# A change to a kernel

A Trainium2 kernel in Tile. Each change is traced through the code before it is run; then its result is given, and at the end why.

## The inputs

From the reference program:

~~~python
D_MODEL = 1024
BATCH = 1
SEQ = 512
DEPTH = 1
HEAD_DIM = 64
N_SB = 4
N_MOBA = 4
N_FOX = 4
N_DSA = 4
BRANCH_W = 4 * HEAD_DIM
N_BRANCH = 4
Q_BLOCK = 128
MOBA_BLOCK = 256
MOBA_TOPK = 3
MOBA_Q_CHUNK = 32
DSA_TOPK = 256
IDX_HEADS = 8
IDX_DIM = 32
T5_BUCKETS = 32
T5_MAX_DIST = 128
D_FF = 2816
CONV_W = 3
RMS_EPS = 1e-6
NEG_BIG = -1e30
IN_SIZES = (
    [BRANCH_W] * 3
    + [BRANCH_W] * 3
    + [BRANCH_W] * 3 + [N_FOX]
    + [BRANCH_W, HEAD_DIM, HEAD_DIM]
    + [IDX_HEADS * IDX_DIM, IDX_DIM, IDX_HEADS]
)
P_IN = int(sum(IN_SIZES))
IN_SPLITS = tuple(int(v) for v in np.cumsum(IN_SIZES)[:-1])
DEPTH_2 = 2
MIX_WIDTH = D_MODEL
N_GROUPS = 4
GROUP_WIDTH = MIX_WIDTH // N_GROUPS
EPS = 1e-6
ROPE_THETA = 10000.0
MLA_HEADS = 4
MLA_NOPE = 64
MLA_ROPE = 32
MLA_V = GROUP_WIDTH // MLA_HEADS
MLA_Q_LORA = 256
MLA_KV_LORA = 128
ATTN_BLOCK = 128
SG_HEADS = 4
SG_CHUNK = 128
SG_HALF = GROUP_WIDTH
HG_HEADS = 4
HG_KEY = 128
HG_VAL = GROUP_WIDTH // HG_HEADS
RET_QK = 64
def setup_inputs(seed=0):
    out = dict(first_inputs(seed))
    for name, value in second_inputs(seed + 1).items():
        if name != "x":
            out[name + "_2"] = value
    return out
def setup_inputs(seed=0):
    import zlib
    import numpy as np
    out = dict(_drawn_inputs(seed))
    spreads = {}
    factors = {}
    for name, (base, spread) in spreads.items():
        noise = np.random.default_rng([zlib.crc32(name.encode()), seed]).standard_normal(out[name].shape)
        drawn = base * np.exp(spread * noise) if base else spread * noise
        out[name] = __import__('jax').numpy.asarray(drawn.astype(out[name].dtype))
    for name, factor in factors.items():
        out[name] = (out[name] * factor).astype(out[name].dtype)
    return out
~~~

## The kernel

This version passes the check below. Parts that the changes do not touch are left out, as marked.

~~~python
import math
from contextlib import ExitStack, contextmanager
import numpy as np
import concourse.bass as bass
import concourse.tile as tile
from concourse import mybir
from concourse.bass import AP
F32 = mybir.dt.float32
F32R = mybir.dt.float32r
BF16 = mybir.dt.bfloat16
I32 = mybir.dt.int32
U32 = mybir.dt.uint32
# ... lines 13 to 15 left out
P = 128
T = 512
NT = 4
# ... lines 19 to 24 left out
def shape_constants():
# ... lines 26 to 34 left out
    def rotation(n, base, width):
        half = n // 2
        m = np.zeros((P, width), f)
        for b in range(0, width, n):
            for j in range(half):
                m[base + b + half + j, b + j] = -1
                m[base + b + j, b + half + j] = 1
        return m
    restart = np.ones((P, 2, T), f)
    restart[:, 0, ::64] = 0
    restart[:, 1, ::128] = 0
    c["restart"] = restart.reshape(P, 2 * T)
# ... lines 47 to 54 left out
    for w in (1, 2, 4, 8, 16, 32, 64):
        s, t = i[:, None], i[None, :]
        t = t[:, t[0] % (2 * w) >= w]
        masks.append(((s // (2 * w) == t // (2 * w)) & (s % (2 * w) < w)).astype(f))
    c["levels"] = np.concatenate(masks, 1)
    lg = np.log1p(-np.power(2.0, -(5.0 + np.arange(4))))
    rel = np.arange(T)[None, :] - i[:, None]
# ... lines 62 to 73 left out
    sel = np.zeros((4, 512), f)
    for h in range(4):
        sel[h, h * 128:(h + 1) * 128] = -1
# ... lines 77 to 88 stand in the diff
class Net:
    def __init__(self, ctx, tc, a):
        self.tc, self.nc, self.a = tc, tc.nc, a
        nc = tc.nc
        pool = lambda **k: ctx.enter_context(tc.tile_pool(**k))
# ... lines 94 to 110 stand in the diff
        self.ones = cp.tile([P, 1], F32, name="ones")
        nc.vector.memset(self.ones, 1.0)
        self.mhalf = cp.tile([P, 16], F32, name="mhalf")
        nc.vector.memset(self.mhalf, -0.5)
        self.halfpi = cp.tile([P, 1], F32, name="halfpi")
        nc.vector.memset(self.halfpi, math.pi / 2)
        self.identb = cp.tile([P, P], BF16, name="identb")
        nc.vector.tensor_copy(self.identb, self.ident)
        self.identr = cp.tile([P, P], F32R, name="identr")
        nc.vector.tensor_copy(self.identr, self.ident)
    def push(self, gen, soon=False):
        w = Work(gen)
        self.queue.insert(1 if soon else len(self.queue), w)
        return w
    def step(self):
        w = self.queue[0]
        try:
            self.spent += next(w.gen)
        except StopIteration:
            w.done = True
            self.queue.pop(0)
    def need(self, *works):
        while not all(w.done for w in works):
# ... lines 134 to 137 left out
    def merge(self, streams, total, end):
        self.spent = 0.0
        live = list(streams)
        while live:
            s = min(live, key=Stream.time)
# ... lines 143 to 152 stand in the diff
        return f"{s}{self.n}"
    PLACE = {"h": "H", "mix": "H", "xh": "X", "xl": "X", "mh": "X", "ml": "X", "uh": "U", "ul": "U",
# ... lines 155 to 178 stand in the diff
    def small(self, n, name="m"):
        return self.tp.tile([P, n], F32, name=self.nm(name), tag=f"t{n}")
    def copy(self, out, in_):
        self.flip ^= 1
        if self.flip:
            self.nc.scalar.activation(out, in_, AF.Copy)
        else:
            self.nc.vector.tensor_copy(out, in_)
    def split(self, src, hi, lo, scale=None):
        nc = self.nc
        if scale is None:
            nc.scalar.activation(hi, src, AF.Copy)
            nc.vector.tensor_tensor(lo, src, hi.bitcast(F32), op=OP.subtract)
        else:
            nc.scalar.activation(hi, src, AF.Copy, scale=scale)
            nc.vector.scalar_tensor_tensor(lo, src, scale, hi.bitcast(F32), op0=OP.mult, op1=OP.subtract)
    def wunit(self, W, k0, nk, segs, rep=1):
        nc = self.nc
        ncol = sum(n for _, n in segs)
        raw = self.rp.tile([P, 1024], F32, name=self.nm("raw"), tag="raw")
        rv = raw[:, :nk * ncol].rearrange("p (k c) -> p k c", k=nk)
        at = 0
        for c0, n in segs:
            nc.sync.dma_start(rv[:, :, at:at + n],
                              W[k0 * P:(k0 + nk) * P, c0:c0 + n].rearrange("(k p) c -> p k c", p=P))
            at += n
        wh = self.wp.tile([P, 1024], F32R, name=self.nm("wh"), tag="wh")
        wl = self.wp.tile([P, 1024], F32R, name=self.nm("wl"), tag="wl")
        w = rep * ncol
        out = []
        for t in (wh, wl):
            out.append(t[:, :nk * w].rearrange("p (k c) -> p k c", k=nk))
        if rep == 1:
            self.split(raw[:, :nk * ncol], wh[:, :nk * w], wl[:, :nk * w])
        else:
            v = [t[:, :nk * w].rearrange("p (k r c) -> p k r c", k=nk, r=rep) for t in (wh, wl)]
            for r in range(rep):
                self.split(rv, v[0][:, :, r], v[1][:, :, r])
        return out
    def units(self, W, K, segs, rep=1):
        ncol = sum(n for _, n in segs) * rep
# ... lines 220 to 223 left out
    def acc(self, out, wh, wl, xh, xl, first, last, swap=False, shared=False):
# ... lines 225 to 229 left out
    def proj_a(self, W, K, segs, xh, xl, evac, rep=1, m=P):
        ncol = sum(n for _, n in segs) * rep
        nm = ncol // m
# ... lines 233 to 258 left out
    def columns(self, parts):
# ... lines 260 to 263 left out
        at = 0
        groups = []
        for key, ap in parts:
            self.col0[key] = at
            r = 0
            while r < ap.shape[0]:
                g, o = divmod(at + r, P)
                n = min(P - o, ap.shape[0] - r)
                if g == len(groups):
                    groups.append([])
                groups[g].append((o, ap[r:r + n]))
                r += n
            at += ap.shape[0]
        for g, items in enumerate(groups):
            t = self.S("rows")
            rows = min(P, total - g * P)
# ... lines 280 to 282 left out
            nc.tensor.transpose(p[:, :rows], t[:rows, :P], self.ident[:rows, :rows])
            nc.vector.tensor_copy(self.colt[:, g * P:g * P + rows], p[:, :rows])
# ... lines 285 to 287 left out
    class Next:
        def __init__(self, net, gain, scales=(None,)):
            self.net, self.gain, self.scales = net, gain, scales
            self.hi, self.lo = [None] * KD, [None] * KD
            self.acc = [None] * len(scales)
        def add(self, k, t):
            net, nc = self.net, self.net.nc
            if self.gain is not None:
                self.hi[k], self.lo[k] = net.S("xh", F32R), net.S("xl", F32R)
                net.split(t, self.hi[k], self.lo[k], self.gain(k))
            for i, scale in enumerate(self.scales):
                sq = net.S("sq")
                if scale is None:
                    nc.scalar.activation(sq, t, AF.Square)
                else:
                    nc.scalar.activation(sq, t, AF.Square, scale=scale(k))
                if self.acc[i] is None:
                    self.acc[i] = sq
                else:
                    nc.vector.tensor_tensor(self.acc[i], self.acc[i], sq, op=OP.add)
        def finish(self):
# ... lines 309 to 314 stand in the diff
        nc = self.nc
        acc = None
        for t in tiles:
            sq = self.S("sq")
            nc.scalar.activation(sq, t, AF.Square)
            if acc is None:
                acc = sq
            else:
                nc.vector.tensor_tensor(acc, acc, sq, op=OP.add)
        return acc
    def token_sums(self, accs):
        nc = self.nc
        p = self.ps()
        for i, acc in enumerate(accs):
            for t in range(NT):
                nc.tensor.matmul(p[:, i * NT + t:i * NT + t + 1], acc[:, t * P:(t + 1) * P], self.ones,
                                 start=True, stop=True)
        return p
    def rstd(self, p, n, width, eps=1e-6):
        nc = self.nc
        ms = self.small(n, "ms")
        nc.vector.tensor_scalar(ms, p, 1.0 / width, eps, op0=OP.mult, op1=OP.add)
# ... lines 337 to 339 left out
    def spread(self, r, name="R"):
        nc = self.nc
        hl = self.tp.tile([P, 4], F32R, name=self.nm("rh"), tag="rh"), self.tp.tile([P, 4], F32R, name=self.nm("rl"), tag="rl")
# ... lines 343 to 348 left out
        R = self.S(name)
        nc.scalar.activation(R, p, AF.Copy)
        return R
    def to_ktiles(self, Y):
        nc = self.nc
        hi, lo = [], []
        for j in range(2):
            p = self.ps()
            for t in range(NT):
                nc.tensor.transpose(p[:, t * P:(t + 1) * P], Y[t][:, j * P:(j + 1) * P], self.ident)
            a, b = self.S("yh", F32R), self.S("yl", F32R)
            self.split(p, a, b)
            hi.append(a)
            lo.append(b)
        return hi, lo
# ... lines 364 to 370 left out
    def enter(self, xin, key):
# ... lines 372 to 381 left out
        hi, lo = [], []
        self.xt = self.dp.tile([KD, P, T], F32, name="xt")
        for k in range(KD):
# ... lines 385 to 391 left out
            hi.append(b)
            lo.append(c)
        return hi, lo, r, self.spread(r)
    def t5_vectors(self):
# ... lines 396 to 401 left out
        oh = [self.S("oh") for _ in cols]
        ng = [self.S("ng") for _ in cols]
        ohr = []
        for i, (c0, n) in enumerate(cols):
            nc.scalar.dma_start(oh[i][:32, :n], a["buckets"][:, c0:c0 + n])
            ohr.append(self.S("ohr", F32R))
            nc.scalar.activation(ohr[i][:32, :n], oh[i][:32, :n], AF.Copy)
            nc.scalar.dma_start(ng[i][:, :n], a["future"][0:1, c0:c0 + n].to_broadcast([P, n]))
        self.vec = []
        for h in range(8):
            d = self.dp.tile([P, 640], F32, name=f"vec{h}")
            self.vec.append(d)
# ... lines 414 to 420 left out
    def t5_tile(self, h):
        z = self.S("z")
        v = self.vec[h]
        self.nc.scalar.dma_start(z, AP(v.tensor, v.offset + 127, [[639, P], [1, T]]))
        return z
    def first_consts(self):
        t = self.S("first")
        self.nc.sync.dma_start(t, self.a["first"])
        self.upper = t[:, :P]
        self.negsuf, self.negones = [self.cp.tile([P, P], F32R, name=n) for n in ("negsuf", "negones")]
        self.nc.vector.tensor_copy(self.negsuf, t[:, P:2 * P])
        self.nc.vector.tensor_scalar(self.negones, t[:, :P], 0.0, -1.0, op0=OP.mult, op1=OP.add)
        self.strictb = self.cp.tile([P, P], BF16, name="strictb")
        self.nc.vector.tensor_copy(self.strictb, t[:, 2 * P:3 * P])
        self.causalb = self.cp.tile([P, P], BF16, name="causalb")
        self.nc.vector.tensor_copy(self.causalb, t[:, 3 * P:])
        self.causal = t[:, 3 * P:]
        self.onesq = self.cp.tile([P, P], F32, name="onesq")
        self.nc.vector.memset(self.onesq, 1.0)
    def to_tiles(self, R, scale, out, m=P, name="qk"):
        nc = self.nc
        def evac(j, p):
            t = self.S(name)
            if scale == 1.0:
                nc.vector.tensor_tensor(t[:m], p[:m], R[:m], op=OP.mult)
            else:
                nc.vector.scalar_tensor_tensor(t[:m], p[:m], scale, R[:m], op0=OP.mult, op1=OP.mult)
            out.append(t)
        return evac
    def softmax_heads(self, mm, add, V, O, masked=False):
        nc = self.nc
        def weights(t, h):
# ... lines 453 to 459 left out
            nm, sm = self.small(1, "nm"), self.small(1, "sm")
            if add is None:
                nc.vector.tensor_reduce(nm, p[:, :n], axis=AX.X, op=OP.max, negate=True)
                nc.scalar.activation(L[:, :n], p[:, :n], AF.Exp, bias=nm, accum_out=sm)
            else:
# ... lines 465 to 467 left out
                nc.vector.tensor_scalar_mul(nm, m, -1.0)
                nc.scalar.activation(L[:, :n], L[:, :n], AF.Exp, bias=nm, accum_out=sm)
# ... lines 470 to 491 left out
    def qk(self, q, k):
        def mm(h, t, p, n):
            rows = slice(64 * (h % 2), 64 * (h % 2) + 64)
# ... lines 495 to 497 left out
    def heads_in(self, W, c0, xh, xl, r, R, extra=0):
# ... lines 499 to 512 left out
    def stick_breaking(self, q, k, V, o):
# ... lines 514 to 516 left out
        for pr in range(2):
            for hh in range(2):
                rows = slice(64 * hh, 64 * hh + 64)
# ... lines 520 to 588 left out
    def select_keys(self, iq, ik, iw, out):
        nc = self.nc
        for t in range(1, NT):
            n = (t + 1) * P
            acc = self.S("isc")
            for h in range(8):
                rows = slice(32 * (h % 4), 32 * (h % 4) + 32)
# ... lines 596 to 615 left out
    def gate(self, i, xh, xl, R, G):
        nc, W = self.nc, self.a["w_gate"][0, i]
# ... lines 618 to 624 left out
    def branch(self, i, G, o, mixed):
        nc, W = self.nc, self.a["w_branch"][0, i]
# ... lines 627 to 636 left out
    def first_mixer(self, xh, xl, r, R, nxt, keep=None):
        nc, a = self.nc, self.a
        W = a["w_in"][0]
# ... lines 640 to 645 left out
        self.push(self.proj_a(W, KD, [(2948, 32)], xh, xl, self.to_tiles(R, 1.0, ik), rep=4))
# ... lines 647 to 650 left out
        G = [[] for _ in range(4)]
# ... lines 652 to 658 left out
        def ready(i, o, name):
            if keep is not None:
                keep(name, o)
            self.need(gates[i])
            self.push(self.branch(i, G[i], o, mixed), soon=True)
            if i < 3:
                gates.append(self.push(self.gate(i + 1, xh, xl, R, G[i + 1])))
        sel = [None] * NT
        def attention():
# ... lines 668 to 675 left out
            O = self.pair("O")
# ... lines 677 to 681 left out
            O = self.pair("O")
            yield from self.softmax_heads(self.qk(q, k), lambda hh, t: cb[hh][:, :(t + 1) * P], value(V), O, masked=True)
            ready(2, self.to_ktiles(O), "o_fx")
# ... lines 685 to 694 left out
            O = self.pair("O")
            yield from self.softmax_heads(self.qk(dq, [dk[0], dk[0]]), add, lambda hh, s: dv[:, s * 64:s * 64 + 64], O)
            ready(3, self.to_ktiles(O), "o_ds")
        self.need(index)
        self.merge([Stream(self.select_keys(iq, ik[0], iw, sel), 72, 0.0, 0.5), Stream(attention(), 64, 0.05, 0.95)],
                   320.0, 1.0)
        mh, ml = [], []
        for k in range(KD):
            u, v = self.S("mh", F32R), self.S("ml", F32R)
            nc.scalar.activation(u, mixed[k], AF.Copy, scale=0.5)
            nc.vector.scalar_tensor_tensor(v, mixed[k], 0.5, u.bitcast(F32), op0=OP.mult, op1=OP.subtract)
            mh.append(u)
            ml.append(v)
        h = []
        for k in range(KD):
            h.append(self.S("h"))
            nc.sync.dma_start(h[k], self.xt[k])
        self.push(self.residual(a["w_out"][0], KD, mh, ml, h, nxt=nxt))
        self.drain()
        return h
    def residual(self, W, K, xh, xl, h, factor=1.0, width=256, nxt=None):
        nc = self.nc
        for c0 in range(0, D, width):
            def evac(j, p):
                t = h[c0 // P + j]
                if factor == 1.0:
                    nc.vector.tensor_tensor(t, t, p, op=OP.add)
                else:
                    nc.vector.scalar_tensor_tensor(t, p, factor, t, op0=OP.mult, op1=OP.add)
                if nxt is not None:
                    nxt.add(c0 // P + j, t)
# ... lines 726 to 736 stand in the diff
        W = a["w_up"][0]
        for mp in range(11):
            res = {}
            for part in range(2):
                def evac(j, p):
                    m = mp * 2 + j
                    c = part * KF + m
                    t, u = self.S("hd"), self.S("cv")
                    nc.vector.tensor_tensor(t, p, R, op=OP.mult)
                    nc.scalar.activation(u, t, AF.Identity, bias=self.col("conv_b", c), scale=self.col("conv_w", 88 + c))
                    nc.vector.scalar_tensor_tensor(u[:, 1:], t[:, :T - 1], self.col("conv_w", 44 + c), u[:, 1:], op0=OP.mult, op1=OP.add)
                    nc.vector.scalar_tensor_tensor(u[:, 2:], t[:, :T - 2], self.col("conv_w", c), u[:, 2:], op0=OP.mult, op1=OP.add)
                    res[part, j] = u
                self.push(self.proj_a(W, KD, [(part * FF + mp * 256, 256)], xh, xl, evac))
                self.drain()
            for j in range(2):
                g, u = res[0, j], res[1, j]
                nc.scalar.activation(g, g, AF.Gelu)
# ... lines 755 to 757 left out
                uh.append(x)
                ul.append(y)
        self.push(self.residual(a["w_down"][0], KF, uh, ul, h, nxt=nxt))
        self.drain()
    def next_between(self):
        c = self.cp.tile([P, 8], F32, name="cc")
# ... lines 764 to 766 left out
    def between(self, h, norm):
        nc = self.nc
        p = self.token_sums(norm.acc)
        r1 = self.rstd(p[:, :NT], NT, D)
        sq = self.small(4, "sq")
        nc.vector.tensor_tensor(sq, r1, r1, op=OP.mult)
        nc.vector.tensor_tensor(sq, p[:, NT:2 * NT], sq, op=OP.mult)
        r2 = self.rstd(sq, NT, D)
        rr = self.small(4, "rr")
        nc.vector.tensor_tensor(rr, r1, r2, op=OP.mult)
        RR, R1 = self.spread(rr), self.spread(r1)
# ... lines 778 to 789 stand in the diff
        uh, ul = [], []
        for mp in range(11):
            g = []
            def evac_g(j, p):
                t = self.S("g")
                nc.vector.tensor_tensor(t, p, R, op=OP.mult)
                nc.scalar.activation(t, t, AF.Silu)
                g.append(t)
            def evac_u(j, p):
# ... lines 799 to 803 left out
                uh.append(x)
                ul.append(y)
            self.push(self.proj_a(Wg, KD, [(mp * 256, 256)], xh, xl, evac_g))
            self.push(self.proj_a(Wu, KD, [(mp * 256, 256)], xh, xl, evac_u))
            self.drain()
        self.push(self.residual(Wd, KF, uh, ul, h, 0.5, nxt=nxt))
        self.drain()
    def layer_consts(self):
        t = self.S("layer")
        n = self.a["layer"].shape[1]
        self.nc.sync.dma_start(t[:, :n], self.a["layer"])
        return {"rot64": t[:, :128], "rot32": t[64:96, 128:160],
                "upper": t[:, 160:288], "inv": t[:, 288:290]}
    def rope_tables(self, c):
# ... lines 818 to 821 left out
        nc.scalar.dma_start(ip, src[0:1, :].to_broadcast([P, T]))
        nc.vector.tensor_copy(pi32, ip)
        self.rope = self.dp.tile([4, P, T], F32, name="rope")
        parts = []
        rest = 2 * math.pi
        for bits in (2.0 ** -5, 2.0 ** -13, 2.0 ** -21):
            v = math.floor(rest / bits) * bits
            parts.append(v)
            rest -= v
        parts.append(float(np.float32(rest)))
# ... lines 832 to 849 left out
    def lower_bounds(self):
# ... lines 851 to 854 left out
        for l in range(2):
            self.lb.append(self.cp.tile([P, 4], F32, name=f"lb{l}"))
            self.omlb.append(self.cp.tile([P, 4], F32, name=f"omlb{l}"))
# ... lines 858 to 873 left out
    def row(self, ap):
        t = self.S("row")
        self.nc.scalar.dma_start(t[:, :256], ap.unsqueeze(0).to_broadcast([P, 256]))
        return t[:, :256]
    def gated_norm(self, O, gate, gain, centred):
        nc = self.nc
        ms = self.small(16, "gm")
        v = lambda x: x.rearrange("p (h d) -> p h d", h=4)
        b = lambda x, t: x[:, t * 4:t * 4 + 4].unsqueeze(2).to_broadcast([P, 4, 64])
        if centred:
            mean = self.small(16, "gmean")
            for t in range(NT):
                nc.vector.tensor_reduce(mean[:, t * 4:t * 4 + 4], v(O[t]), axis=AX.X, op=OP.add)
            nc.vector.tensor_scalar_mul(mean, mean, 1.0 / 64)
            for t in range(NT):
                nc.vector.tensor_tensor(v(O[t]), v(O[t]), b(mean, t), op=OP.subtract)
        for t in range(NT):
            sq = self.S("osq")
            nc.gpsimd.tensor_tensor(sq[:, :256], O[t], O[t], op=OP.mult)
            nc.vector.tensor_reduce(ms[:, t * 4:t * 4 + 4], v(sq[:, :256]), axis=AX.X, op=OP.add)
        rs = self.rstd(ms, 16, 64)
        for t in range(NT):
            nc.gpsimd.tensor_tensor(gate[t], gate[t], gain, op=OP.mult)
            nc.vector.tensor_tensor(v(O[t]), v(O[t]), b(rs, t), op=OP.mult)
            nc.gpsimd.tensor_tensor(O[t], O[t], gate[t], op=OP.mult)
        return O
    def rows_in(self, W, c0, xh, xl, r, func, out, name="V"):
# ... lines 901 to 904 left out
            nc.scalar.activation(out[t], p, func, scale=r[:, t:t + 1])
        return self.push(self.proj_b(W, KD, [(c0, 256)], xh, xl, evac)), out
# ... lines 907 to 913 stand in the diff
        restart = [self.S("rst") for _ in range(2)]
        for i in range(2):
            nc.sync.dma_start(restart[i], self.a["restart"][:, i * T:(i + 1) * T])
        Of = [self.S("O") for _ in range(2)]
        O = [Of[t // 2][:, (t % 2) * 256:(t % 2 + 1) * 256] for t in range(NT)]
        for pr in range(2):
            (wf, F), (wq, Q) = env["f"][pr], env["q"][pr]
            self.need(wf, wq)
            K = []
            for j in range(2):
                h, f = pr * 2 + j, F[j]
                K.append(self.S("kk"))
                nc.scalar.activation(f, f, AF.Sigmoid)
                nc.vector.tensor_scalar(f, f, self.omlb[l][:, h:h + 1], self.lb[l][:, h:h + 1], op0=OP.mult, op1=OP.add)
                nc.vector.tensor_scalar(K[j], f, -1.0, 1.0, op0=OP.mult, op1=OP.add)
                nc.vector.tensor_scalar_max(f, f, 2.0 ** -63)
            B = []
            for j in range(2):
                nc.scalar.activation(F[j], F[j], AF.Ln)
                B.append([self.S("b") for _ in range(2)])
                for b, keep in zip(B[j], restart):
                    nc.vector.tensor_tensor_scan(b, keep, F[j], 0.0, op0=OP.mult, op1=OP.add)
            yield
# ... lines 937 to 943 stand in the diff
        blk = lambda x: x.rearrange("p (n w) -> p n w", w=P)
        p = self.ps()
# ... lines 946 to 949 left out
        for i in range(7):
            w = 1 << i
            n = T // (2 * w)
# ... lines 953 to 969 left out
                                      m.unsqueeze(1).to_broadcast([P, NT, nb, w]),
                                      p[:, :256].rearrange("p (t n w) -> p t n w", t=NT, w=w))
            yield
        work, V = hv_work
        self.need(work)
        e, qx, kx = self.S("e"), self.S("qx"), self.S("kx")
        nc.scalar.activation(e, b128, AF.Exp)
        nc.vector.tensor_tensor(qx[:, P:], q[:, P:], e[:, P:], op=OP.mult)
        nc.vector.tensor_tensor(blk(kx)[:, :3], blk(b128)[:, :3, P - 1:P].to_broadcast([P, 3, P]), blk(b128)[:, :3], op=OP.subtract)
        nc.scalar.activation(kx[:, :384], kx[:, :384], AF.Exp)
        nc.gpsimd.tensor_tensor(kx[:, :384], kx[:, :384], kk[:, :384], op=OP.mult)
        pt = self.ps()
        for t in range(3):
            nc.tensor.transpose(pt[:, t * P:(t + 1) * P], kx[:, t * P:(t + 1) * P], self.ident)
# ... lines 984 to 995 left out
        for t in range(NT):
# ... lines 997 to 999 left out
            if t:
                nc.tensor.matmul(o, qx[:, s], st[:, (t - 1) * 64:t * 64], start=False, stop=True)
# ... lines 1002 to 1004 left out
        yield
    def rotate(self, t, cos, sin, rot, rows):
        nc = self.nc
        p = self.ps()
        nc.tensor.matmul(p[rows], rot, t[rows], start=True, stop=True)
        u = self.S("ro")
        nc.vector.tensor_tensor(u[rows], p[rows], sin[rows], op=OP.mult)
        nc.gpsimd.tensor_tensor(t[rows], t[rows], cos[rows], op=OP.mult)
        nc.gpsimd.tensor_tensor(t[rows], t[rows], u[rows], op=OP.add)
    def retention(self, env, l, c):
        nc = self.nc
        (wq, q), (wk, k), (wv, V), (wg, G) = env["rq"], env["rk"], env["rv"], env["rg"]
        self.need(wq, wk, wv)
        cos, sin = self.load_rope(0), self.load_rope(1)
        full = slice(0, P)
        for t in q + k:
            self.rotate(t, cos, sin, c["rot64"], full)
            yield
        Of = [self.S("O") for _ in range(2)]
        O = [Of[t // 2][:, (t % 2) * 256:(t % 2 + 1) * 256] for t in range(NT)]
        for h in range(4):
            g = self.S("dec")
            nc.sync.dma_start(g, self.a["decay"][:, h * T:(h + 1) * T])
            rows = slice(64 * (h % 2), 64 * (h % 2) + 64)
            sc = []
            for s in range(NT):
                n = T - s * P
                p = self.ps()
                nc.tensor.matmul(p[:, :n], k[h // 2][rows, s * P:(s + 1) * P], q[h // 2][rows, s * P:], start=True, stop=True)
                x = self.S("rs")
                nc.vector.tensor_tensor(x[:, :n], p[:, :n], g[:, :n], op=OP.mult)
                sc.append(x)
                yield
            po = self.ps()
            hv = slice(h * 64, (h + 1) * 64)
            for t in range(NT):
                for s in range(t + 1):
                    nc.tensor.matmul(po[:, t * 64:(t + 1) * 64], sc[s][:, (t - s) * P:(t - s + 1) * P], V[s][:, hv],
                                     start=s == 0, stop=s == t)
            for i in range(2):
# ... lines 1045 to 1051 stand in the diff
        lat, pe = env["cq"][1] + env["ckv"][1], env["pe"][1]
        p = self.token_sums([self.sumsq(lat[:2]), self.sumsq(lat[2:])])
        ms = self.small(8, "mms")
        nc.vector.tensor_scalar(ms[:, :4], p[:, :4], 1.0 / 256, 1e-6, op0=OP.mult, op1=OP.add)
        nc.vector.tensor_scalar(ms[:, 4:], p[:, 4:8], 1.0 / 128, 1e-6, op0=OP.mult, op1=OP.add)
        rr = self.small(8, "mr")
        nc.gpsimd.tensor_tensor(rr, ms, self.mhalf[:, :8], op=OP.pow)
        Rq, Rk = self.spread(rr[:, :4]), self.spread(rr[:, 4:])
        lh, ll = [], []
        for i in range(3):
            x, y = self.S("lh", F32R), self.S("ll", F32R)
            self.split(lat[i], x, y, self.col("mla_q_norm", 2 * l + i) if i < 2 else self.col("mla_kv_norm", l))
            lh.append(x)
            ll.append(y)
        cos, sin = self.load_rope(2), self.load_rope(3)
        rope = slice(64, 96)
        q, k = [], []
        queries = self.push(self.proj_a(a["mla_w_uq_2"][l], 2, [(0, 384)], lh[:2], ll[:2],
                                        self.to_tiles(Rq, 96 ** -0.5, q, m=96), m=96))
        yield
        self.need(queries)
        for t in q:
            self.rotate(t, cos, sin, c["rot32"], rope)
            yield
        self.rotate(pe[0], cos, sin, c["rot32"], rope)
        wh, wl = self.wunit(a["mla_w_ukv_2"][l], 0, 1, [(0, 512)])
        V = self.pair("V")
        for h in range(4):
# ... lines 1080 to 1085 left out
            k.append(t)
        v = [x[:, 0].rearrange("p (h c) -> p h c", h=4)[:, :, 64:] for x in (wh, wl)]
        for t in range(NT):
            p = self.ps()
            s = slice(t * P, (t + 1) * P)
            self.acc(p[:, :256].rearrange("p (h c) -> p h c", h=4), v[0], v[1], lh[2][:, s], ll[2][:, s], True, True, swap=True)
            nc.scalar.activation(V[t], p[:, :256], AF.Copy, scale=rr[:, 4 + t:5 + t])
        def mm(h, t, p, n):
# ... lines 1094 to 1100 stand in the diff
        u, z = env["u"][1], env["v"][1]
        wt = []
        for j in range(2):
# ... lines 1104 to 1112 left out
            wt.append(w)
        gain = self.row(a["sg_ln_2"][l])
# ... lines 1115 to 1123 left out
        Vs = [self.S("Vs") for _ in range(2)]
# ... lines 1125 to 1131 left out
        Y = self.pair("Y")
        yield
        for h in range(4):
            p = self.ps()
            nc.tensor.matmul(p[:, :256], wt[h // 2][:, (h % 2) * P:(h % 2 + 1) * P], Vs[h // 2][:, (h % 2) * 256:(h % 2 + 1) * 256],
                             start=True, stop=True)
            b = self.col("sg_b_s", l * 4 + h)
            hv = slice(h * 64, (h + 1) * 64)
# ... lines 1140 to 1147 stand in the diff
        tin = lambda c0, **k: self.tiles_in(W, c0, xh, xl, R, **k)
        rin = lambda c0, func, **k: self.rows_in(W, c0, xh, xl, r, func, [], **k)
        env = {"f": [tin(1440, name="hq")], "q": [tin(928, name="hq")]}
        env["hv"] = rin(1952, AF.Copy)
        env["f"].append(tin(1696, name="hq"))
        env["q"].append(tin(1184, name="hq"))
        env["hg"] = rin(2208, AF.Silu)
        env["cq"], env["ckv"], env["pe"] = tin(0), tin(256, n=128), tin(320, n=96, m=96)
        env["rv"], env["rg"] = rin(2976, AF.Copy), rin(3232, AF.Silu)
        env["rq"], env["rk"] = tin(2464, name="hq"), tin(2720, name="hq")
        env["u"], env["v"] = rin(416, AF.Gelu, name="hq"), rin(672, AF.Gelu, name="hq")
        left = [4]
        c = {}
        def part(name, y):
            y = self.to_ktiles(y)
            if keep is not None:
# ... lines 1164 to 1181 stand in the diff
        pin = self.pair("pin")
        for t in range(NT):
            nc.sync.dma_start(pin[t], a["p_2"][l, 0, t * P:(t + 1) * P, :])
        ph, pl = self.to_ktiles(pin)
        for mp in range(4):
            g = []
            def evac_g(j, p):
# ... lines 1189 to 1191 left out
                g.append(t)
            def evac_p(j, p):
# ... lines 1194 to 1196 left out
                nxt.add(mp * 2 + j, t)
            self.push(self.proj_a(a["ple_w_gate_2"][l], KD, [(mp * 256, 256)], xh, xl, evac_g))
            self.push(self.proj_a(a["ple_w_proj_2"][l], 2, [(mp * 256, 256)], ph, pl, evac_p))
            self.drain()
    def store(self, h, out, norm=None, key=None):
        nc = self.nc
        if key is not None:
            r = self.rstd(self.token_sums(norm.acc)[:, :NT], NT, D)
            for k in range(KD):
                nc.scalar.activation(h[k], h[k], AF.Copy, scale=self.col(key, k))
        for t in range(NT):
            for j in range(2):
                p = self.ps()
                for k in range(4):
                    nc.tensor.transpose(p[:, k * P:(k + 1) * P], h[j * 4 + k][:, t * P:(t + 1) * P], self.ident)
                o = self.S("out")
                if key is not None:
                    nc.vector.tensor_scalar_mul(o, p, r[:, t:t + 1])
                else:
                    nc.vector.tensor_copy(o, p)
                nc.sync.dma_start(out[t * P:(t + 1) * P, j * T:(j + 1) * T], o)
    def load_columns(self):
# ... lines 1219 to 1221 left out
        self.columns([
            ("norm_mix_g", m(a["norm_mix_g"])), ("norm_ffn_g", m(a["norm_ffn_g"])), ("norm_final_g", v(a["norm_final_g"])),
            ("ffn1_norm", m(a["ffn1_norm_2"])), ("mix_norm", m(a["mix_norm_2"])), ("ffn2_norm", m(a["ffn2_norm_2"])),
            ("ple_norm", m(a["ple_norm_2"])), ("final_norm", v(a["final_norm_2"])),
            ("conv_b", m(a["conv_b"])), ("conv_w", a["conv_w"][0].rearrange("j (n p) -> (j n) p", p=P)),
            ("mla_q_norm", m(a["mla_q_norm_2"])), ("mla_kv_norm", m(a["mla_kv_norm_2"])),
            ("hg_lb_logits", m(a["hg_lb_logits_2"])), ("sg_b_s", a["sg_b_s_2"].rearrange("l h t -> (l h) t")),
# ... lines 1229 to 1235 stand in the diff
            h = self.first_mixer(xh, xl, r, R, norm)
            self.rope_tables(self.layer_consts())
# ... lines 1238 to 1257 stand in the diff
    "ffn1_w_down_2", "mix_norm_2", "w_in_2", "mla_q_norm_2", "mla_w_uq_2", "mla_kv_norm_2", "mla_w_ukv_2",
    "sg_ln_2", "sg_w_s_2", "sg_b_s_2", "hg_lb_logits_2", "hg_norm_2", "ret_norm_2", "w_out_2", "ffn2_norm_2",
    "ffn2_w_gate_2", "ffn2_w_up_2", "ffn2_w_down_2", "ple_norm_2", "ple_w_proj_2", "ple_w_gate_2", "final_norm_2",
]
def kernel(**inputs):
    import concourse.bacc as _bacc
    import concourse.tile as _tile
    from concourse.bass_utils import run_bass_kernel_spmd as _run
# ... lines 1266 to 1271 left out
    out = nc.dram_tensor("out_0_dram", (1, T, D), F32, kind="ExternalOutput").ap()
# ... lines 1273 to 1276 left out
~~~

## The check

Each version is built for the chip and then run in the instruction-level simulator with its race detector on. The run must end, and the outputs must be finite and agree with the reference within bounds. A version can fail by a data race, a semaphore race, a deadlock, NaN or inf, wrong values, a read of memory that it has not written, or a refusal by the build. The simulator fills memory that was never written with NaN and refuses most reads of bytes that still belong to an earlier tile. Tile gives a tile its slot at its first write; tiles of one tag take their slots in the order in which the code first writes them, while other ready work may be reordered; a deadlock over slots is found when the kernel is built.

## Change 1, to the kernel above

~~~diff
--- before.py
+++ after.py
@@ -77,12 +77,14 @@
     c["heads"] = sel
     return {k: np.ascontiguousarray(v.astype(f)) for k, v in c.items()}
 PASS = 0.2134 / 512
+MA, MB = 10, 14
+RAW, SPL = 4, 4
 class Work:
     def __init__(self, gen):
         self.gen, self.done = gen, False
 class Stream:
-    def __init__(self, gen, n, start, end):
-        self.gen, self.n, self.start, self.end = gen, n, start, end
+    def __init__(self, gen, n, start, end, lane=""):
+        self.gen, self.n, self.start, self.end, self.lane = gen, n, start, end, lane
         self.at = 0.0
     def time(self):
         return self.start + (self.end - self.start) * self.at / self.n
@@ -94,17 +96,15 @@
         self.cp = pool(name="cp", bufs=1)
         self.slots = {"H": 8, "X": 16, "T": 6}
         self.pools = dict.fromkeys(self.slots, pool(name="sp", bufs=1))
-        self.rp = pool(name="rp", bufs=4)
-        self.wp = pool(name="wp", bufs=4)
+        self.rp = pool(name="rp", bufs=RAW)
+        self.wp = pool(name="wp", bufs=SPL)
         self.tp = pool(name="tp", bufs=8)
-        self.pp = pool(name="pp", bufs=4, space=bass.MemoryType.PSUM)
         self.dp = pool(name="dp", bufs=1, space=bass.MemoryType.DRAM)
         self.n = 0
         self.flip = 0
         self.queue = []
         self.spent = 0.0
-        self.turn = 0
-        self.wide = False
+        self.lane = ""
         cp = self.cp
         self.ident = cp.tile([P, P], F32, name="ident")
         nc.sync.dma_start(self.ident, a["ident"])
@@ -143,10 +143,12 @@
             if self.queue and self.spent / total * end < s.time():
                 self.step()
                 continue
+            self.lane = s.lane
             try:
                 s.at += next(s.gen) or 1
             except StopIteration:
                 live.remove(s)
+            self.lane = ""
         self.drain()
     def nm(self, s):
         self.n += 1
@@ -155,24 +157,28 @@
              "qk": "W", "V": "W", "hq": "Q", "yh": "Y", "yl": "Y", "oh": "Y", "ol": "Y", "gate": "G"}
     SHORT = ("R", "sq", "g", "u", "hd", "cv", "rows", "out")
     def S(self, name="s", dt=F32):
-        tag = self.PLACE.get(name, "T" if name in self.SHORT else "A")
+        tag = self.PLACE.get(name, "T" if name in self.SHORT else "A" + self.lane)
         if tag not in self.slots:
             tag = "T"
         return self.pools[tag].tile([P, T], dt, name=self.nm(name), tag=tag, bufs=self.slots[tag])
     @contextmanager
-    def phase(self, **slots):
-        with self.tc.tile_pool(name=self.nm("ph"), bufs=1, reuse_waits="tile") as p:
+    def phase(self, banks, **slots):
+        pool = lambda **k: self.tc.tile_pool(name=self.nm("ph"), bufs=1, reuse_waits="tile", **k)
+        with pool() as p, pool(space=bass.MemoryType.PSUM) as q:
             self.slots.update(slots)
             self.pools.update(dict.fromkeys(slots, p))
+            self.banks, self.bank_pool = banks, q
             yield
         for t in slots:
             del self.slots[t], self.pools[t]
+    def bank(self, tag, name):
+        if tag not in self.banks:
+            tag = "P" if tag[0] == "P" and "P" in self.banks else "W"
+        return self.bank_pool.tile([P, T], F32, name=self.nm(name), tag="b" + tag, bufs=self.banks[tag])
     def ps(self):
-        return self.pp.tile([P, T], F32, name=self.nm("p"), tag="P")
+        return self.bank("P" + self.lane, "p")
     def wps(self):
-        self.turn += 1
-        tag = "P" if self.wide and self.turn % 8 >= 4 else "W"
-        return self.pp.tile([P, T], F32, name=self.nm("w"), tag=tag)
+        return self.bank("W", "w")
     def pair(self, name):
         t = [self.S(name) for _ in range(2)]
         return [t[i // 2][:, (i % 2) * 256:(i % 2 + 1) * 256] for i in range(4)]
@@ -309,6 +315,9 @@
             net = self.net
             r = net.rstd(net.token_sums(self.acc)[:, :NT], NT, D)
             return self.hi, self.lo, r, net.spread(r)
+        def ready(self):
+            hi, lo, _, R = self.finish()
+            return hi, lo, R
     def next_norm(self, key, l=0):
         return self.Next(self, lambda k: self.col(key, 8 * l + k))
     def sumsq(self, tiles):
@@ -726,11 +735,9 @@
             yield from self.proj_a(W, K, [(c0, width)], xh, xl, evac)
     def conv_ffn(self, h, norm, nxt):
         nc, a = self.nc, self.a
-        self.wide = True
-        xh, xl, _, R = norm.finish()
-        with self.phase(U=44):
+        with self.phase({"W": 8}, U=44):
+            xh, xl, _, R = norm.finish()
             self.conv_hidden(h, xh, xl, R, nxt)
-        self.wide = False
     def conv_hidden(self, h, xh, xl, R, nxt):
         nc, a = self.nc, self.a
         uh, ul = [], []
@@ -778,12 +785,10 @@
         for k, t in enumerate(h):
             nc.vector.scalar_tensor_tensor(t, t, self.col("norm_final_g", k), R1, op0=OP.mult, op1=OP.mult)
         return norm.hi, norm.lo, RR
-    def swiglu(self, h, xh, xl, R, which, l, nxt):
-        nc, a = self.nc, self.a
-        self.wide = True
-        with self.phase(U=44):
+    def swiglu(self, h, norm, which, l, nxt):
+        with self.phase({"W": 8}, U=44):
+            xh, xl, R = norm()
             self.swiglu_hidden(h, xh, xl, R, which, l, nxt)
-        self.wide = False
     def swiglu_hidden(self, h, xh, xl, R, which, l, nxt):
         nc, a = self.nc, self.a
         Wg, Wu, Wd = (a[f"{which}_w_{n}_2"][l] for n in ("gate", "up", "down"))
@@ -907,7 +912,7 @@
     def tiles_in(self, W, c0, xh, xl, R, m=P, n=256, name="qk"):
         out = []
         return self.push(self.proj_a(W, KD, [(c0, n)], xh, xl, self.to_tiles(R, 1.0, out, m, name), m=m)), out
-    def hgrn(self, env, l):
+    def hgrn(self, env, l, c):
         nc = self.nc
         masks = self.S("lv")
         nc.sync.dma_start(masks[:, :448], self.a["levels"])
@@ -937,7 +942,7 @@
             for j in range(2):
                 yield from self.hgrn_head(pr * 2 + j, K[j], Q[j], *B[j], env["hv"], Of, masks)
         self.need(env["hg"][0])
-        env["y"] = self.gated_norm(O, env["hg"][1], self.row(self.a["hg_norm_2"][l]), False)
+        env["yc"] = self.gated_norm(O, env["hg"][1], self.row(self.a["hg_norm_2"][l]), False)
     def hgrn_head(self, h, kk, q, b64, b128, hv_work, Of, masks):
         nc = self.nc
         sc = self.S("sc")
@@ -1045,7 +1050,7 @@
                 self.copy(Of[i].rearrange("p (t d) -> p t d", t=2)[:, :, hv],
                           po[:, i * 128:(i + 1) * 128].rearrange("p (t d) -> p t d", t=2))
         self.need(wg)
-        env["y"] = self.gated_norm(O, G, self.row(self.a["ret_norm_2"][l]), True)
+        env["yd"] = self.gated_norm(O, G, self.row(self.a["ret_norm_2"][l]), True)
     def mla(self, env, l, c):
         nc, a = self.nc, self.a
         self.need(env["cq"][0], env["ckv"][0], env["pe"][0])
@@ -1094,7 +1099,7 @@
             nc.tensor.matmul(p[:, :n], q[h][:96, t * P:(t + 1) * P], k[h][:96, :n], start=True, stop=True)
         O = self.pair("O")
         yield from self.softmax_heads(mm, None, lambda hh, s: V[s][:, hh * 64:hh * 64 + 64], O, masked=True)
-        env["y"] = O
+        env["ya"] = O
     def spatial(self, env, l, c):
         nc, a = self.nc, self.a
         self.need(env["u"][0], env["v"][0])
@@ -1140,8 +1145,11 @@
             for t in range(NT):
                 nc.vector.scalar_tensor_tensor(Y[t][:, hv], p[:, t * 64:(t + 1) * 64], b, u[t][:, hv], op0=OP.add, op1=OP.mult)
             yield
-        env["y"] = Y
+        env["yb"] = Y
     def mixer(self, h, l, norm, nxt, keep=None):
+        with self.phase({"W": 2, "P1": 3, "P2": 3}, W=16, Q=8, Y=4, A1=MA, A2=MB):
+            self.mixer_parts(h, l, norm, nxt, keep)
+    def mixer_parts(self, h, l, norm, nxt, keep):
         nc, a = self.nc, self.a
         W = a["w_in_2"][l]
         xh, xl, r, R = norm.finish()
@@ -1164,18 +1172,17 @@
                 keep(f"y{l}{name}", y)
             at = 256 * "abcd".index(name)
             left[0] -= 1
-            self.push(self.residual(a["w_out_2"][l][at:at + 256], 2, *y, h, width=512, nxt=None if left[0] else nxt))
-        def all_parts():
-            c.update(self.layer_consts())
-            for name, gen in (("c", self.hgrn(env, l)), ("a", self.mla(env, l, c)),
-                              ("d", self.retention(env, l, c)), ("b", self.spatial(env, l, c))):
-                yield from gen
-                part(name, env["y"])
-        with self.phase(W=12, Q=8, Y=4, A=20):
-            self.merge([Stream(all_parts(), 80, 0.05, 0.95)], 180.0, 1.0)
+            self.push(self.residual(a["w_out_2"][l][at:at + 256], 2, *y, h, width=256, nxt=None if left[0] else nxt))
+        def parts(*names):
+            if not c:
+                c.update(self.layer_consts())
+            for name in names:
+                yield from getattr(self, {"a": "mla", "b": "spatial", "c": "hgrn", "d": "retention"}[name])(env, l, c)
+                part(name, env.pop("y" + name))
+        self.merge([Stream(parts("c"), 34, 0.05, 0.8, "1"), Stream(parts("a", "d", "b"), 50, 0.3, 0.95, "2")], 180.0, 1.0)
     def ple(self, h, l, norm, nxt):
-        xh, xl, _, R = norm.finish()
-        with self.phase(Y=4, A=8):
+        with self.phase({"W": 4, "P": 4}, Y=4, A=8):
+            xh, xl, _, R = norm.finish()
             self.ple_terms(h, l, xh, xl, R, nxt)
     def ple_terms(self, h, l, xh, xl, R, nxt):
         nc, a = self.nc, self.a
@@ -1229,7 +1236,7 @@
         ])
     def run(self, out):
         norm = self.next_norm("norm_ffn_g")
-        with self.phase(W=14, G=8, Y=4, A=18):
+        with self.phase({"W": 4, "P": 4}, W=14, G=8, Y=4, A=18):
             xin = self.load_x()
             self.load_columns()
             xh, xl, r, R = self.enter(xin, "norm_mix_g")
@@ -1238,20 +1245,19 @@
             self.lower_bounds()
         nxt = self.next_between()
         self.conv_ffn(h, norm, nxt)
-        xh, xl, R = self.between(h, nxt)
+        start = lambda n=nxt: self.between(h, n)
         for l in range(2):
             norm = self.next_norm("mix_norm", l)
-            self.swiglu(h, xh, xl, R, "ffn1", l, norm)
+            self.swiglu(h, start, "ffn1", l, norm)
             nxt = self.next_norm("ffn2_norm", l)
             self.mixer(h, l, norm, nxt)
             norm = self.next_norm("ple_norm", l)
-            xh, xl, _, R = nxt.finish()
-            self.swiglu(h, xh, xl, R, "ffn2", l, norm)
+            self.swiglu(h, nxt.ready, "ffn2", l, norm)
             nxt = self.next_norm("ffn1_norm", 1) if l == 0 else self.Next(self, None)
             self.ple(h, l, norm, nxt)
-            if l == 0:
-                xh, xl, _, R = nxt.finish()
-        self.store(h, out, nxt, "final_norm")
+            start = nxt.ready
+        with self.phase({"W": 8}):
+            self.store(h, out, nxt, "final_norm")
 _INS = [
     "x", "norm_mix_g", "norm_ffn_g", "norm_final_g", "w_in", "fox_b_f", "t5_bias", "w_gate", "w_branch", "w_out",
     "w_up", "conv_w", "conv_b", "w_down", "p_2", "positions_2", "ffn1_norm_2", "ffn1_w_gate_2", "ffn1_w_up_2",
~~~

### Trace

1. The diff, hunk by hunk.
   - Constants: `MA, MB = 10, 14`, `RAW, SPL = 4, 4`. `Stream` gains `lane`.
   - `__init__`: `rp` and `wp` keep 4 buffers. The PSUM pool `pp` and the fields `turn` and `wide` go, and `self.lane` comes.
   - `merge`: sets the lane around `next(s.gen)`.
   - `S`: default tag becomes `"A" + self.lane`.
   - `phase`: also opens a PSUM pool. `bank`, `ps` and `wps` draw from it.
   - `ready`: a three-value `finish`.
   - `conv_ffn`, `swiglu`, `ple`: norms finish inside the phase.
   - Parts store `yc`, `yd`, `ya`, `yb`.
   - `mixer`: phase of banks 2+3+3 and slots `W=16, Q=8, Y=4, A1=MA, A2=MB`. Residual width goes from 512 to 256, and two streams replace one.
   - `run`: phases take banks, and `store` gets its own phase.

2. PSUM. One `[P, T]` F32 tile is 512 × 4 = 2048 bytes, one bank. Phase totals are 4+4, 8, 2+3+3, 4+4 and 8, so none exceeds eight banks. In the mixer before the merge, `ps()` asks for "P". It is absent, and "P" is not a key, so `tag` becomes "W". With lane "1" it is "P1". Every printed `ps()` use is inside a phase.

3. Do two "W" banks starve a projection? The residual at width 256 has two outputs. The MLA query projection has `ncol` 384 and `m=96`, so `nm = 4`. Its body is left out. If all four accumulate together, outputs 0 and 1 can still finish and be evacuated while 2 and 3 wait, since other ready work may be reordered. No cycle follows from printed lines.

4. Lanes and names. `need` can step queued work under a lane. The printed evacuations use "hq", "qk" and "V", or the T names, which do not depend on the lane. `env.pop("y" + name)` asks for `yc`, `ya`, `yd`, `yb`, each stored at the end of its own generator. All four generators now accept `(env, l, c)`, with `c` added to `hgrn`. `start` is called within `swiglu`'s phase and returns three values in both forms. These names close.

5. SBUF in the mixer phase. Per partition each `S` tile is 2048 bytes.
   - Phase slots: 16 + 8 + 4 + 10 + 14 = 52, or 106496 bytes.
   - Lasting slots H, X, T: 8 + 16 + 6 = 30, or 61440 bytes.
   - `rp`: raw is 1024 × 4 = 4096 bytes, four buffers, 16384 bytes.
   - `wp`: two tags, wh and wl, 4096 bytes each, four buffers, 32768 bytes.
   - Sum: 106496 + 61440 + 16384 + 32768 = 217088 bytes, which is 212 KiB.

   The lasting pools remain open beside the phase pool, so nothing overlaps in that sum.

6. The limit. The Trainium skill's SBUF page gives 224 KiB active per partition on trn2, less 16 KiB of descriptor scratch, so about 208 KiB, or 212992 bytes. The excess is 4096 bytes before `cp` and `tp` are counted.

   `cp` adds ident 512, identr 512, identb 256, negsuf and negones 1024, strictb and causalb 512, and onesq 512: 3328 bytes, plus `colt` and smaller tiles. `tp` adds eight buffers per tag. The overshoot is thus more than 7 KiB.

7. Does that count agree with the passing code? Its mixer had 12 + 8 + 4 + 20 = 44 phase slots, 90112 bytes, and a total of 200704 bytes (196 KiB), leaving 12 KiB for `cp` and `tp`. The U phases and the first phase (14 + 8 + 4 + 18) also have 44. The new phase adds eight slots, 16384 bytes, and nothing in SBUF was shrunk. The count fits the old code and not the new. Lines 1266 to 1271, where the builder object may be configured, are left out; a smaller scratch cannot be shown from what is printed.

8. Are 10 A1 slots enough for `hgrn`? Suppose the space did fit. Stream "c" starts at 0.05, ahead of 0.3, so it also writes "layer" under lane "1". It then writes lv (1), rst (2), kk (2) and b (4): ten slots with "layer".

   In head 0, after the levels, `b64` of head 0 may be free. Leaving "layer" out altogether, the live tiles are lv, rst 2, kk 2, b128 of head 0, both b of head 1, sc and e: ten. `nc.vector.tensor_tensor(qx[:, P:], ...)` needs an eleventh.

9. Can one of those ten be released first?
   - e is read by qx.
   - kk and b128 of head 0 are read for kx, whose first write comes after qx in the same tag.
   - sc waits for the output matmuls.
   - kk and b of head 1 wait for that head, whose own sc comes later in the tag.
   - rst waits for pair 1's scans, which write later b tiles. lv is needed by the later heads.

   None is released, and the other stream uses A2, so it returns no A1 slot except possibly "layer", which was not counted. This is a second fault: a cycle over slots.

10. Remaining places. `store` in `phase({"W": 8})` takes new `S` tiles only from the T tag and banks only from W. In `ple`, 4+4 banks with Y=4, A=8 add up to less SBUF than before. No new operand form appears.

11. Weighing. Two faults are fixed by the text on every schedule: 212 KiB of tiles plus constants against about 208 KiB, and eleven live A1 tiles in ten slots. Both belong to the build. The mixer phase's pool must have its space before its instructions can be ordered into slots, so lack of space is expected to be met first. A builder that leaves the scratch unreserved would instead reach the deadlock. The forecast is a refusal for space.

Verdict before the run: the build refuses it (chance of passing: 4 in 100).

### Result

The version was refused by the build.

~~~text
ValueError: Not enough space for pool "ph1985" with 104 kb per partition, max_allocated=0 in MemoryType.SB. There was 91.65625 kb per partition left
  Pool allocated at kernel.py:167
  line 1279, in kernel: with _tile.TileContext(nc) as tc, ExitStack() as ctx:
~~~

## Trying a fix

Steps 5 to 7 found it: the mixer's 52 slots are the 104 kb of "ph1985"; 91.65625 kb is left, 12.34375 short. Shrinking `RAW`, `SPL` and `W` pays without starving A1, whose ten slots steps 8 and 9 found too few.

~~~diff
--- before.py
+++ after.py
@@ -78,6 +78,6 @@
     return {k: np.ascontiguousarray(v.astype(f)) for k, v in c.items()}
 PASS = 0.2134 / 512
-MA, MB = 10, 14
-RAW, SPL = 4, 4
+MA, MB = 15, 13
+RAW, SPL = 2, 3
 class Work:
     def __init__(self, gen):
@@ -1148,5 +1148,5 @@
         env["yb"] = Y
     def mixer(self, h, l, norm, nxt, keep=None):
-        with self.phase({"W": 2, "P1": 3, "P2": 3}, W=16, Q=8, Y=4, A1=MA, A2=MB):
+        with self.phase({"W": 2, "P1": 3, "P2": 3}, W=13, Q=8, Y=4, A1=MA, A2=MB):
             self.mixer_parts(h, l, norm, nxt, keep)
     def mixer_parts(self, h, l, norm, nxt, keep):
~~~

Two raw buffers and one buffer each of wh and wl return 16 KiB, so 107.65625 KiB is left. The phase asks for 13 + 8 + 4 + 15 + 13 = 53 slots, 106 KiB, and fits. A1 now holds "layer", the ten tiles of step 8, qx and some level temporaries. The left-out level, softmax and spatial lines may need more than 15 or 13 slots, and fewer weight or W slots may close a new cycle; that is the main risk. Chance of passing: 66 in 100.

The patched version passed the check.

The run confirms that 53 slots fit once `rp` and `wp` give back 16 KiB, and that no slot deadlock follows; it was not run on a chip. The patch cures the fault for the check. It gives up two raw buffers, one `wh` and one `wl` buffer, and three of the W slots and one A2 slot that the change asked for. No run tested `MA` alone, and 15 and 13 allow for left-out lines.

## Why change 1 failed

The rule is the builder's, from the message: a pool must fit in what the open pools leave per partition. Before the change, the mixer's `W=12, Q=8, Y=4, A=20` was 44 slots, 88 KiB, which fits beside the same lasting pools. The change added eight slots and shrank none of those pools.

On a chip. The build refuses this version, so no program exists and nothing reaches a chip.

The trace in hindsight. The forecast was right. Steps 5 to 7 decided it. Step 6's excess of more than 7 KiB is a sound lower bound.

False: step 10, "add up to less SBUF than before": `ple` had Y=4, A=8 already, so the same 12 slots, 24 KiB.

Steps 8 and 9, the A1 cycle, were not run: no version with ten A1 slots got past the space test. The claim that `sc` stays held rests on left-out lines, so step 11's "fixed by the text on every schedule" is too strong for that second fault. The patched version, with `MA` at 15, shows no such deadlock, which does not prove that ten would be too few. Step 3's two "W" banks stay in the patched version and did not deadlock. Step 7's doubt about the scratch is settled: the space ran out.

To carry over. When a change alters the slots of a phase or of a pool that stays open beside it, add the phase's slots times tile bytes to every pool still open, and compare the sum with what a partition offers. The passing version's total checks the count but is not the limit: the patched mixer's pools together take 2 KiB more than the passing ones. A repair may shrink the lasting pools, the phase or both.
